# A change to a kernel

A Trainium2 kernel in raw Bass. Each change is traced through the code before it is run; then its result is given, and at the end why.

## The inputs

From the reference program:

~~~python
D_MODEL = 1024
BATCH = 1
SEQ = 512
DEPTH = 2
DEC_BATCH = 1
DEC_SEQ = 32
PAST_LEN = 256
CHUNK = 64
Q_BLOCK = 128
EPS = 1e-6
H_A = 8
A_NOPE = 64
A_ROPE = 32
A_V = 64
Q_LORA = 384
KV_LORA = 256
ROPE_THETA = 10000.0
H_B = 8
D_B = 64
H_C = 8
D_C = 64
H_IDX = 8
D_IDX = 64
TOPK_MAX = 256
NUM_BUCKETS = 32
MAX_DISTANCE = 256
N_BRANCH = 3
MIX_W = 512
D_FF = 2816
IN_SPLITS = (Q_LORA, KV_LORA, A_ROPE,
             H_B * D_B, H_B * D_B, H_B * D_B,
             H_C * D_C, D_C, D_C, H_IDX * D_IDX, D_IDX, H_IDX,
             D_MODEL, D_MODEL, D_MODEL)
IN_OFFSETS = tuple(int(o) for o in np.cumsum(IN_SPLITS)[:-1])
N_IN = int(sum(IN_SPLITS))
kernel_name = 'hybrid_mla_stickbreak_dsa_stream'
_drawn_inputs = setup_inputs
def setup_inputs(seed: int = 0) -> dict:
    key = jax.random.key(seed)
    ks = jax.random.split(key, 24)
    def nrm(k, shape, scale):
        return jax.random.normal(k, shape, jnp.float32) * scale
    def gain(k, shape):
        return 1.0 + 0.02 * jax.random.normal(k, shape, jnp.float32)
    return {
        'x_prompt': nrm(ks[0], (BATCH, SEQ, D_MODEL), 1.0),
        'x_sample': nrm(ks[1], (DEC_BATCH, DEC_SEQ, D_MODEL), 1.0),
        'cache_mla_ckv': nrm(ks[2], (DEPTH, DEC_BATCH, PAST_LEN, KV_LORA), 1.0),
        'cache_mla_krope': nrm(ks[3], (DEPTH, DEC_BATCH, PAST_LEN, A_ROPE), 1.0),
        'cache_sb_k': nrm(ks[4], (DEPTH, DEC_BATCH, PAST_LEN, H_B, D_B), 1.0),
        'cache_sb_v': nrm(ks[5], (DEPTH, DEC_BATCH, PAST_LEN, H_B, D_B), 1.0),
        'cache_dsa_k': nrm(ks[6], (DEPTH, DEC_BATCH, PAST_LEN, D_C), 1.0),
        'cache_dsa_v': nrm(ks[7], (DEPTH, DEC_BATCH, PAST_LEN, D_C), 1.0),
        'cache_dsa_kidx': nrm(ks[8], (DEPTH, DEC_BATCH, PAST_LEN, D_IDX), 1.0),
        'rel_bias': nrm(ks[9], (NUM_BUCKETS, H_C), 0.3),
        'ffn_pre_gain': gain(ks[10], (DEPTH, 2, D_MODEL)),
        'w_ffn_up': nrm(ks[11], (DEPTH, 2, D_MODEL, 2 * D_FF), D_MODEL ** -0.5),
        'w_ffn_down': nrm(ks[12], (DEPTH, 2, D_FF, D_MODEL), D_FF ** -0.5),
        'ffn_post_gain': gain(ks[13], (DEPTH, 2, D_MODEL)),
        'mix_pre_gain': gain(ks[14], (DEPTH, D_MODEL)),
        'w_in': nrm(ks[15], (DEPTH, D_MODEL, N_IN), D_MODEL ** -0.5),
        'mla_q_norm': gain(ks[16], (DEPTH, Q_LORA)),
        'w_mla_uq': nrm(ks[17], (DEPTH, Q_LORA, H_A * (A_NOPE + A_ROPE)), Q_LORA ** -0.5),
        'mla_kv_norm': gain(ks[18], (DEPTH, KV_LORA)),
        'w_mla_ukv': nrm(ks[19], (DEPTH, KV_LORA, H_A * (A_NOPE + A_V)), KV_LORA ** -0.5),
        'w_branch': nrm(ks[20], (DEPTH, N_BRANCH, MIX_W, D_MODEL), MIX_W ** -0.5),
        'w_o': nrm(ks[21], (DEPTH, D_MODEL, D_MODEL), D_MODEL ** -0.5),
        'mix_post_gain': gain(ks[22], (DEPTH, D_MODEL)),
    }
def setup_inputs(seed=0):
    import zlib
    import numpy as np
    out = dict(_drawn_inputs(seed))
    spreads = {}
    factors = {'mla_q_norm': 6.367, 'mla_kv_norm': 2.973}
    for name, (base, spread) in spreads.items():
        noise = np.random.default_rng([zlib.crc32(name.encode()), seed]).standard_normal(out[name].shape)
        drawn = base * np.exp(spread * noise) if base else spread * noise
        out[name] = __import__('jax').numpy.asarray(drawn.astype(out[name].dtype))
    for name, factor in factors.items():
        out[name] = (out[name] * factor).astype(out[name].dtype)
    return out
~~~

## The kernel

This version passes the check below. Parts that the changes do not touch are left out, as marked.

~~~python
import math
from contextlib import ExitStack
import numpy as np
import concourse.bass as bass
from concourse import mybir
F32 = mybir.dt.float32
F32R = mybir.dt.float32r
BF16 = mybir.dt.bfloat16
ALU = mybir.AluOpType
ACT = mybir.ActivationFunctionType
AX_X = mybir.AxisListType.X
P = 128
DEPTH, D, D_FF = 2, 1024, 2816
SEQ, NEW, PAST = 512, 32, 256
TOK = SEQ + NEW
HALF = TOK // 2
NKEY = SEQ + PAST + NEW
KEY_NEW = SEQ + PAST
# ... lines 19 to 23 left out
KD, KF = D // P, D_FF // P
# ... lines 25 to 30 left out
SCALE_A = (64 + 32) ** -0.5
# ... lines 32 to 35 left out
SLOT = 2048
NSLOT = 4
CH_FFN = KF + 2 * KD
CH_MIX = 48
CH_LAYER = 2 * CH_FFN + CH_MIX
assert CH_LAYER % NSLOT == 0
CH_A, CH_M, CH_B = 0, CH_FFN, CH_FFN + CH_MIX
PC_FFN = 2 * KF + 2 * KD
N_IN = 27
PC_MIX = N_IN + 48 + 8
PC_A, PC_M, PC_B = 0, PC_FFN, PC_FFN + PC_MIX
PC_LAYER = 2 * PC_FFN + PC_MIX
PIECE = 1408
T_FFN = (2 * KF + KD) // 2
T_MIX = 26
T_LAYER = 2 * T_FFN + T_MIX
T_A, T_M, T_B = 0, T_FFN, T_FFN + T_MIX
NORMS = {"pre_a": (0, 0, 8), "post_a": (1, 8, 8), "mix": (2, 16, 8), "q": (3, 24, 3), "kv": (4, 27, 2),
         "mix_post": (5, 29, 8), "pre_b": (6, 37, 8), "post_b": (7, 45, 8)}
N_NORM, N_SQ = 8, 53
LAG = 5
QUARTER = TOK // 4
SPREAD = {n: i for i, n in enumerate(("pre_a", "post_a", "mix", "mix_post", "pre_b", "post_b"))}
STEPS = [(p, s) for p in range(4) for s in range(NBLK)] + [(4, 4)]
N_STEP = len(STEPS)
N_PAIR = 10
N_HP = 4
N_BP = N_HP * NBLK
N_BU = N_BP + 3
MASK_AT = [0, 128, 384, 768, 1280]
# ... lines 66 to 72 stand in the diff
    t += [f"kA{i}" for i in range(4)] + [f"vA{i}" for i in range(4)] + ["pad"]
    return t + [f"wo{n}" for n in range(KD)]
MERGES = [(b, n) for b in (1, 0, 2) for n in range(KD)]
N_MERGE = len(MERGES)
FILLS = [[(0, 16), (16, 32), (32, 40), (40, 48), (48, 60), (60, 72)], [(0, 24), (24, 48), (48, 60), (60, 72)]] * 4
FILL = [(n, a, b) for n, spans in enumerate(FILLS) for a, b in spans]
TILES = mixer_tiles()
assert len(TILES) == 2 * T_MIX
TILE = {name: i for i, name in enumerate(TILES)}
V_CHUNKS = 4
LATE_TILES = TILES[8:12] + TILES[14:27]
# ... lines 84 to 90 left out
IN_PIECES = ([(i // 2, (i % 2) * 1024, 1024) for i in range(6)] + [(3 + i, 0, 1024) for i in range(V_CHUNKS)]
# ... lines 92 to 94 left out
PIECE_OF = {t: i for i, t in enumerate(TILES[:6])} | {t: 10 + i for i, t in enumerate(LATE_TILES)} | {f"wo{n}": N_IN + 48 + n for n in range(KD)}
V_DONE = {f"V{i}": i + 1 for i in range(V_CHUNKS - 1)}
VA_KEYS = [(0, 1), (2, 3), (4, 5), (6,)]
def build(nc, d):
    with ExitStack() as ctx:
# ... lines 100 to 103 left out
        PS = ctx.enter_context(nc.psum_tensor("PS", [P, 8, 512], F32))
        xT = sb("xT", [P, KD, TOK])
        uT_at = nc.sbuf_base
        uT = sb("uT", [P, KD, TOK])
        uT_r = nc.alloc_sbuf_tensor_at("uT_r", [P, KD, TOK], F32R, offset=uT_at)
        ring_at = nc.sbuf_base
        ring = sb("ring", [P, NSLOT, SLOT])
        ring_r = nc.alloc_sbuf_tensor_at("ring_r", [P, NSLOT, SLOT], F32R, offset=ring_at)
# ... lines 112 to 115 left out
        rstd = sb("rstd", [P, TOK])
# ... lines 117 to 127 left out
        def region_r(name, at, *shape):
            return nc.alloc_sbuf_tensor_at(name, [P, *shape], F32R, offset=arena_at + 4 * at)
# ... lines 130 to 138 left out
        u_l = region_r("u_l", 2 * KF * TOK, KD, TOK)
        piece_h = region_r("piece_h", (ARENA - 2 * PIECE) // 8 * 8, 2, PIECE)
        piece_f = region_r("piece_f", 30336, 2, 1024)
        gate_s = sq
# ... lines 143 to 148 stand in the diff
        qC = region(4832, 4, TOK)
        qB = region(7008, 4, TOK)
        kB = region(9184, 4, NKEY)
        kr = region(12384, NKEY)
        msk = arena[:, 13536:13536 + 784].bitcast(BF16)
        ckv = region(14320, KKV, NKEY)
        qI = region(15920, 4, SEQ + P)
# ... lines 156 to 164 left out
        vw_f = region(22296, SEQ + P)
# ... lines 166 to 191 left out
        merged = xT
        S = {n: sem(n) for n in (
            "consts_in", "gain_in", "table_out", "table_in", "xnew", "hready", "sq_ready", "sq_used",
            "root", "inv", "spread_first", "spread", "rstd_in", "yscaled", "cache_in", "rows_out", "y_out", "idx_done", "idx_rel", "idx_acc",
            "sel_ready", "lat_ready", "rope_step", "qr_ready", "dve_step", "act_step", "sb_done", "sb_soft",
# ... lines 197 to 203 stand in the diff
        loaded = [sem(f"slot_loaded{i}") for i in range(NSLOT)]
        blk = ctx.enter_context(nc.Block())
        def alone(eng):
            eng.nop(nofuse=True)
        def unit(u):
            return PS[:, 2 * u:2 * u + 2, :]
        def g_of(l, c):
            return gain[:, l, c:c + 1]
# ... lines 212 to 224 left out
        def turn_of(name):
            return T_M + TILE[name] // 2
# ... lines 227 to 234 left out
        def copy_probs(eng, copy, l, c, q):
# ... lines 236 to 238 left out
            tiles = key_tiles(STEPS[q][1])
# ... lines 240 to 245 left out
        def _(sp):
# ... lines 247 to 263 left out
            def ffn(l, ab, t0, c0, after):
                w0 = ab * KF
                with sp.Fori(0, 4) as i:
                    for j in range(4):
                        consumed(l, 1, t0 + i * 4 + j)
                        load(one("w_up", l, w0 + i * 4 + j + 4), 2048, c0 + j)
                for f in range(16, KF - 4):
                    consumed(l, 1, t0 + f)
                    load(one("w_up", l, w0 + f + 4), 2048, c0 + f)
                for f in range(KF - 4, KF):
                    consumed(l, 1, t0 + f)
                    load(one("w_dn", l, ab * 16 + f - KF + 4), 1408, c0 + f)
                with sp.Fori(0, 3) as i:
                    for j in range(4):
                        if j % 2 == 0:
                            consumed(l, j // 2, t0 + KF + i)
                        load(one("w_dn", l, ab * 16 + i * 4 + j + 4), 1408, c0 + KF + j)
                for j in range(4):
                    if after:
                        if j % 2 == 0:
                            consumed(l, j // 2, t0 + KF + 3)
                        after(j, c0 + KF + 12 + j)
# ... lines 286 to 317 left out
        def _(pool):
# ... lines 319 to 322 left out
            def low(l, p0, i, ch, at, n, buf=piece_m):
                pool.wait_ge(S["w_high"], l * PC_LAYER + p0 + i + 1)
                hi, w = buf[:, ch[1], 0:n].bitcast(F32), ring[:, ch[0] % NSLOT, at:at + n]
                nc.gpsimd.tensor_tensor(ring_r[:, ch[0] % NSLOT, at:at + n], w, hi, ALU.subtract).then_inc(S["w_low"], 1)
            def ffn(l, p0, c0):
                for j in range(8):
                    low(l, p0, j, (c0 + j // 2, j % 2), (j % 2) * 1024, 1024, piece_f if j < 2 else piece_h)
                with pool.Fori(0, 4) as i:
                    for j in range(8):
                        low(l, p0, i * 8 + 8 + j, (c0 + j // 2, j % 2), (j % 2) * 1024, 1024, piece_h)
                for j in range(40, 2 * KF):
                    low(l, p0, j, (c0 + j // 2, j % 2), (j % 2) * 1024, 1024, piece_h)
                for j in range(2 * KD):
                    low(l, p0, 2 * KF + j, (c0 + KF + j, j % 2), 0, PIECE, piece_h)
            for l in range(DEPTH):
                ffn(l, PC_A, CH_A)
                if l == 0:
                    pool.wait_ge(S["tab_sb"], 1)
                    pool.dma_start(d["t5"], topw_tab[0:H, :].unsqueeze(1).broadcast_to([H, P, NREL])).then_inc(S["table_out"], 16)
# ... lines 342 to 349 stand in the diff
                pool.wait_ge(S["xnew"], l * 24 + 16)
                alone(pool)
# ... lines 352 to 360 stand in the diff
                    dst = dst.rearrange("l p a b -> p (l a) b" if len(src.shape) == 3 else "l p a b -> p (l a b)")
                    pool.dma_start(dst, src).then_inc(S[out], 16)
# ... lines 363 to 373 stand in the diff
                row("s_kc", kC[0:DH, KEY_NEW:NKEY])
                row("p_vb", VB[:, 0:4, :])
                row("s_vb", VB[0:NEW, 6, :])
                row("p_vc", VC[:, 0:4, :])
                row("s_vc", VC[0:NEW, 6, :])
# ... lines 379 to 381 left out
                pool.dma_start(d["o_kr"][bass.ds(l, 1)].rearrange("l p b -> p (l b)")[:, 0:SEQ], kr[0:ROPE, 0:SEQ]).then_inc(S["rows_out"], 16)
                pool.dma_start(d["o_kr"][bass.ds(l, 1)].rearrange("l p b -> p (l b)")[:, SEQ:TOK], kr[0:ROPE, KEY_NEW:NKEY]).then_inc(S["rows_out"], 16)
# ... lines 384 to 391 left out
                def split(b, o, n):
                    for k in range(4):
                        alone(pool)
                        nc.gpsimd.tensor_copy(o_h[b][:, k, :], o[:, k, :]).then_inc(S["split"], 1)
                    for k in range(4):
                        pool.wait_ge(S["split"], l * 16 + n + k + 1)
                        nc.gpsimd.tensor_tensor(o_l[b][:, k, :], o[:, k, :], o_h[b][:, k, :].bitcast(F32), ALU.subtract).then_inc(S["split"], 1)
# ... lines 399 to 439 left out
        def _(pe):
            mm = nc.tensor.matmul
# ... lines 442 to 444 left out
            pe.sem_inc(S["root"], 1)
# ... lines 446 to 474 left out
            def spread(l, norm):
                pe.wait_ge(S["inv"], l * N_NORM + NORMS[norm][0] + 1)
                n = l * len(SPREAD) + SPREAD[norm]
                for half in range(2):
                    for bank in (6, 7):
                        j = 2 * (bank - 6) + half
                        ins = mm(PS[:, bank, QUARTER * half:QUARTER * half + QUARTER], ones[32 * j:32 * j + 1, :],
                                 root_q[32 * j:32 * j + 1, :], start=half == 0, stop=True, skip_group_check=True)
                        if half == 0:
                            ins.then_inc(S["spread_first"], 1)
                    if half == 0:
                        pe.wait_ge(S["spread_first"], 2 * n + 2)
                        alone(pe)
                ins.then_inc(S["spread"], 1)
            def square_sum(l, norm, k):
                j, q0, K = NORMS[norm]
                if k == 0 and norm != "kv":
                    pe.wait_ge(S["root"], l * N_NORM + j + 1)
                pe.wait_ge(S["sq_ready"], l * N_SQ + q0 + k + 1)
                if norm == "kv" and k == 0:
                    pe.wait_ge(S["idx_rel"], l * 32 + 34)
                if norm in SPREAD:
                    sum_quarters(sq[:, k % 2, :], k == 0, k == K - 1).then_inc(S["sq_used"], 1)
                    return
                for b in range(2):
                    ins = mm(PS[:, (6 if norm == "kv" else 4) + b, 0:HALF], ones, sq[:, (k + (norm == "kv")) % 2, HALF * b:HALF * b + HALF],
                             start=k == 0, stop=k == K - 1)
                ins.then_inc(S["sq_used"], 1)
# ... lines 503 to 510 left out
            def split_product(l, u, piece, hs, w_l, x_h, x_l, first=True, last=True, buf=piece_m):
                K = len(x_h)
                pe.wait_ge(S["w_high"], piece + 1)
                for k in range(K):
                    w = buf[:, hs, k * P:(k + 1) * P]
                    for n, x in enumerate((x_h, x_l)):
                        for b in range(2):
                            mm(PS[:, 2 * u + b, 0:HALF], w, x[k][:, HALF * b:HALF * b + HALF],
                               start=first and k == 0 and n == 0, stop=False)
                pe.wait_ge(S["w_low"], piece + 1)
                for k in range(K):
                    for b in range(2):
# ... lines 523 to 529 stand in the diff
                            before(k)
                        pe.wait_ge(S[ready[0]], ready[1] + k + 1)
                        for g in range(2):
                            if k == 0:
# ... lines 534 to 540 stand in the diff
                        spread(l, spread_at_end)
                    if k >= LAG:
                        q = k - LAG
                        for g in range(2):
# ... lines 545 to 551 stand in the diff
            def ffn(l, t0, c0, p0, pre, post, h0):
                u_h, u_lo = [uT_r[:, k, 0:TOK] for k in range(KD)], [u_l[:, k, :] for k in range(KD)]
                def up(f, ch):
                    for g in range(2):
                        open_tile(l, g, t0 + f)
                        split_product(l, g, l * PC_LAYER + p0 + f * 2 + g, g, ring_r[:, ch % NSLOT, g * 1024:g * 1024 + 1024],
                                      u_h, u_lo, buf=piece_h)
# ... lines 559 to 567 left out
                pe.wait_ge(vacated[1], l * T_LAYER + t0 + 11 + 2)
                def down(u, turn, n, ch):
                    open_tile(l, u, turn)
                    for kh in range(2):
                        if kh and u == 0:
                            pe.wait_ge(vacated[1], l * T_LAYER + t0 + KF + 2)
                        split_product(l, u, l * PC_LAYER + p0 + 2 * KF + n * 2 + kh, kh, ring_r[:, (ch + kh) % NSLOT, :],
                                      [act_h[:, 11 * kh + k, :] for k in range(11)], [act_l[:, 11 * kh + k, :] for k in range(11)],
                                      first=kh == 0, last=kh == 1, buf=piece_h)
                alone(pe)
                with pe.Fori(0, 2) as i:
                    for j in range(4):
# ... lines 580 to 588 stand in the diff
                    t = TILE[name]
                    open_tile(l, t % 2, T_M + t // 2)
                    product(t % 2, steps, **kw)
                def split_tile(name, x_h, x_l, chunk_of, at):
                    t, piece = TILE[name], PIECE_OF[name]
                    open_tile(l, t % 2, T_M + t // 2)
                    split_product(l, t % 2, l * PC_LAYER + PC_M + piece, (piece if piece < N_IN else piece - N_IN) % 2, ring_r[:, (ch + chunk_of) % NSLOT, at:at + 1024],
# ... lines 596 to 605 stand in the diff
                banks = [2 * (TILE[f"v{s // 2}"] % 2) + s % 2 for s in range(4)] + [4]
                pe.wait_ge(S["hready"], l * 24 + 16)
                for n in range(2):
                    open_tile(l, TILE[f"v{n}"] % 2, turn_of(f"v{n}"))
                for i in range(4):
                    piece = 6 + i
                    slot, at, _ = IN_PIECES[piece]
                    w_h, w_l = piece_m[:, piece % 2, :], ring_r[:, (ch + slot) % NSLOT, at:at + 1024]
                    pe.wait_ge(S["w_high"], l * PC_LAYER + PC_M + piece + 1)
# ... lines 615 to 619 left out
                    pe.wait_ge(S["w_low"], l * PC_LAYER + PC_M + piece + 1)
                    for s in range(5):
                        for kk in range(2):
                            k, n = 2 * i + kk, slice(512 * kk, 512 * kk + 512)
                            ins = mm(PS[:, banks[s], :], tokens(uT_r, k, s), w_l[:, n], start=False, stop=k == KD - 1)
                        if i == 3 and s == 1:
                            ins.then_inc(done[TILE["v0"] % 2], 1)
                    ins.then_inc(S["v_step"] if i < 3 else done[TILE["v1"] % 2], 1)
                    if i == 0:
                        pe.wait_ge(vacated[TILE["vw"] % 2], l * T_LAYER + turn_of("vw") + 3)
                        alone(pe)
                        for s in range(5):
# ... lines 632 to 637 stand in the diff
                    pe.wait_ge(S["idx_rel"], l * 32 + 2 * p + 2)
                    for e in range(2):
                        mm(PS[:, 6 + e, 0:w], qI[64 * e:64 * e + 64, h // 2, P * s:P * s + P], kI[64 * e:64 * e + 64, k0:k0 + w],
                           start=True, stop=True).then_inc(S["idx_done"], 1)
# ... lines 642 to 650 left out
                for name in ("v0", "v1", "kB2", "kB3"):
                    pe.wait_ge(vacated[TILE[name] % 2], l * T_LAYER + turn_of(name) + 3)
# ... lines 653 to 702 left out
            def tile_span(l, name, x_h, x_l, at, a, e):
                t, piece = TILE[name], l * PC_LAYER + PC_M + PIECE_OF[name]
                u, hs = t % 2, PIECE_OF[name] % 2
                w_l = ring_r[:, (CH_M + at[0]) % NSLOT, at[1]:at[1] + 1024]
# ... lines 707 to 722 left out
            def merge_span(l, m, u, a, e):
                b = MERGES[m][0]
                piece = l * PC_LAYER + PC_M + N_IN + 2 * m
                w_l = ring_r[:, (CH_M + 20 + m) % NSLOT, :]
                for i in range(a, e):
                    gate = i < 48
                    j, K = (i, KD) if gate else (i - 48, 4)
                    x_h, x_l = (uT_r, u_lm) if gate else (o_h[b], o_l[b])
# ... lines 731 to 836 left out
            def attend(l, c):
# ... lines 838 to 890 left out
                def values(q):
# ... lines 892 to 898 left out
                    tiles = key_tiles(s)
                    for hp in range(1 if s < 4 else 4):
                        for t, (_, m, at, vt) in enumerate(tiles):
                            for e in range(2):
                                h = 2 * p + e if s < 4 else 2 * hp + e
                                hv = DH * h if c == 0 else 0
                                if s < 4:
                                    cols, pt = slice(P * s, P * s + P), probT[n % 2][0:m, e, at:at + P]
                                else:
                                    i = at + NEW * (h % 4)
                                    cols, pt = slice(NEW * hp, NEW * hp + NEW), probT[n % 2][0:m, h // 4, i:i + NEW]
# ... lines 910 to 937 left out
        def _(act):
# ... lines 939 to 942 left out
            def square(l, norm, k, src, scale=1.0):
                act.wait_ge(S["sq_used"], l * N_SQ + NORMS[norm][1] + k + 1)
                b = (k + (norm == "kv")) % 2
                A(sq[:, b, :] if len(src.shape) == 2 else sq[:, b, :].rearrange("p (a b) -> p a b", a=2),
                  src, ACT.Square, scale=scale).then_inc(S["sq_ready"], 1)
            def root(l, norm, dst=rstd[:], bank=4):
                j, q0, K = NORMS[norm]
                act.wait_ge(S["sq_used"], l * N_SQ + q0 + K + 2)
                if norm in SPREAD:
                    A(root_q, PS[:, 4, 0:QUARTER], ACT.Sqrt, scale=1.0 / (K * P), bias=eps_c[:]).then_inc(S["root"], 1)
# ... lines 953 to 969 stand in the diff
            def first_high(l, c0):
                high(c0, 0, 0, 0, 1024, l, piece_f)
                high(c0, 0, 1, 1024, 1024, l, piece_f)
            def ffn(l, t0, c0, pre, post, v, following):
# ... lines 974 to 979 left out
                for k in range(KD):
                    act.wait_ge(S["xnew"], l * 24 + v * 8 + k + 1)
                    A(uT_r[:, k, 0:TOK], xT[:, k, :], ACT.Copy, scale=g_of(l, c + k)).then_inc(S["u_high"], 1)
# ... lines 983 to 1021 left out
                for n in range(KD):
# ... lines 1023 to 1025 left out
                    if n < KD - 1:
                        act.wait_ge(S["half_read"], q * KD + n + 1)
# ... lines 1028 to 1031 left out
                    square(l, post, n, unit(u)[:, :, 0:HALF])
                    A(y_f[:, n, :].rearrange("p (a b) -> p a b", a=2), unit(u)[:, :, 0:HALF], ACT.Copy).then_inc(vacated[u], 1)
                root(l, post)
            def mixer(l):
# ... lines 1036 to 1056 stand in the diff
                    u = unit_of(name) if at_hand else evac(name)
                    A(dst[:, 0:HALF], PS[:, 2 * u, 0:HALF], ACT.Copy)
                    A(dst[:, HALF:SEQ], PS[:, 2 * u + 1, 0:SEQ - HALF], ACT.Copy)
                    A(dst[:, KEY_NEW:NKEY], PS[:, 2 * u + 1, SEQ - HALF:HALF], ACT.Copy).then_inc(vacated[u], 1)
# ... lines 1061 to 1074 stand in the diff
                        to = dst[DH * e:DH * e + DH]
                        A(to[:, 0:HALF], PS[r:r + DH, 2 * u, 0:HALF], ACT.Copy)
# ... lines 1077 to 1085 stand in the diff
                vw = PS[:, 5, :].rearrange("p (s n) -> p s n", s=4)
                A(VC[:, 0:4, :], vw[:, :, 0:DH], ACT.Copy)
                A(wI[:, 0:4, :], vw[:, :, 96:96 + H], ACT.Copy)
                A(VC[:, 6, :], PS[:, 6, 0:DH], ACT.Copy)
                A(wI[:, 4, :], PS[:, 6, 96:96 + H], ACT.Copy)
                for i in range(1, 3):
                    act.wait_ge(S["v_step"], l * 3 + i + 1)
                    high_in(8 + i)
                for n in range(2):
# ... lines 1095 to 1098 left out
                    A(VB[:, 2 * n:2 * n + 2, :], unit(u), ACT.Copy).then_inc(vacated[u], 1)
# ... lines 1100 to 1209 left out
            def attend(l, c):
                dst = (qAn, qC)[c]
                def softmax(q):
# ... lines 1213 to 1217 left out
                    for e in range(2):
                        ins = A(x[:, e, 0:w], PS[:, e, 0:w] if c == 0 else x[:, e, 0:w], ACT.Exp,
                                scale=SCALE_A if c == 0 else 1.0, bias=nbias[:, b, e:e + 1], accum_out=sums[:, b, e:e + 1])
# ... lines 1221 to 1262 left out
        def _(dve):
# ... lines 1264 to 1274 left out
            halves = lambda v: v.rearrange("p (a b) -> p a b", a=2)
            def invert(l, norm, r=rstd[:]):
# ... lines 1277 to 1279 left out
                dve.wait_ge(S["inv"], l * N_NORM + j + 1)
            def rstd_of(l, norm):
                invert(l, norm, root_q)
                dve.wait_ge(S["spread"], l * len(SPREAD) + SPREAD[norm] + 1)
            def pre_norm(l, norm, v, u_f, u_lo):
                rstd_of(l, norm)
                c0 = NORMS[norm][1]
                def rest(k):
                    dve.wait_ge(S["u_high"], (l * 3 + v) * KD + k + 1)
                    V.tensor_tensor(u_lo[:, k, 0:TOK], u_f[:, k, 0:TOK], uT_r[:, k, 0:TOK].bitcast(F32), ALU.subtract).then_inc(S["hready"], 1)
                for k in range(KD):
                    V.scalar_tensor_tensor(out=halves(u_f[:, k, 0:TOK]), in0=halves(xT[:, k, :]), scalar=g_of(l, c0 + k),
                                           in1=unit(3)[:, :, 0:HALF], op0=ALU.mult, op1=ALU.mult).then_inc(S["u_norm"], 1)
                    if k:
                        rest(k - 1)
                rest(KD - 1)
            def split_input(l, pre, n_y, k):
# ... lines 1297 to 1302 stand in the diff
                    dve.wait_ge(S["sq_ready"], l * N_SQ + c0 + k + 1)
                    if k:
                        dve.wait_ge(S["sq_used"], l * N_SQ + c0 + k + 2)
                    ins = V.tensor_tensor(rstd[:], rstd[:], sq[:, k % 2, :], ALU.add) if k else V.tensor_copy(rstd[:], sq[:, 0, :])
                    ins.then_inc(S["sq_used"], 1)
                rstd_of(l, norm)
                def scale(k):
                    V.scalar_tensor_tensor(out=halves(y[:, k, :]), in0=halves(y[:, k, :]), scalar=g_of(l, c0 + k),
                                           in1=unit(3)[:, :, 0:HALF], op0=ALU.mult, op1=ALU.mult).then_inc(S["yscaled"], 1)
                def add(k):
# ... lines 1313 to 1315 left out
                    V.scalar_tensor_tensor(out=xT[:, k, :], in0=y[:, k, :], scalar=0.5 if half else 1.0, in1=xT[:, k, :],
                                           op0=ALU.mult, op1=ALU.add).then_inc(S["xnew"], 1)
# ... lines 1318 to 1335 left out
            def ffn(l, t0, pre, post, n_y, then):
                q = l * 2 + n_y // 2
                invert(l, pre, root_q)
                dve.wait_ge(S["rstd_in"], q + 1)
                def gated(f, j):
                    g, up = gate_s[:, j, :], unit(1)[:, :, 0:HALF]
                    filled(l, 0, t0 + f)
                    dve.wait_ge(vacated[1], l * T_LAYER + t0 + f + 1)
                    V.tensor_tensor(halves(g), unit(0)[:, :, 0:HALF], halves(rstd[:]), ALU.mult).then_inc(vacated[0], 1)
                    dve.wait_ge(S["silu_done"], q * KF + f + 1)
                    V.tensor_tensor(g, g, rstd[:], ALU.mult).then_inc(S["gate_step"], 1)
                    hi = act_h[:, bass.ds(f, 1)].rearrange("p o n -> p (o n)")
                    lo = act_l[:, bass.ds(f, 1)].rearrange("p o n -> p (o n)")
                    filled(l, 1, t0 + f)
                    dve.wait_ge(S["gate_step"], q * 3 * KF + f * 3 + 1)
                    V.tensor_tensor(halves(hi), halves(g), up, ALU.mult).then_inc(S["gate_step"], 1)
                    V.tensor_tensor(halves(g), halves(g), up, ALU.mult).then_inc(S["gate_step"], 1)
                    dve.wait_ge(S["gate_step"], q * 3 * KF + f * 3 + 3)
                    V.tensor_tensor(lo, g, hi.bitcast(F32), ALU.subtract).then_inc(vacated[1], 1)
                alone(dve)
                with dve.Fori(0, KF // 2) as i:
                    gated(i * 2, 0)
                    gated(i * 2 + 1, 1)
# ... lines 1359 to 1366 stand in the diff
                    a = acc[:, ACC_AT[s]:ACC_AT[s] + w]
                    for h in range(H):
                        dve.wait_ge(S["idx_rel"], l * 32 + i + 3)
                        if h == 0:
                            V.tensor_scalar(a, rel[:, i % 2, 0:w], wI[:, s, h:h + 1], None, ALU.mult).then_inc(S["idx_acc"], 1)
# ... lines 1372 to 1413 left out
                V.tensor_copy(o_h[2][:], qC).then_inc(S["split_c"], 1)
                dve.wait_ge(S["split_c"], l * 2 + 1)
                V.tensor_tensor(o_l[2][:], qC, o_h[2][:].bitcast(F32), ALU.subtract).then_inc(S["split_c"], 1)
# ... lines 1417 to 1419 left out
            def merge(l, m):
                halves = lambda v: v.rearrange("p (a b) -> p a b", a=2)
# ... lines 1422 to 1474 left out
            def branch_b(l):
# ... lines 1476 to 1480 left out
                for u in range(N_BU):
# ... lines 1482 to 1487 left out
                    if u < N_BP and u % 4 in (1, 2):
                        before = sb_s[:, :, 0:256] if u % 4 == 1 else sb_s[:, :, 896:1280]
# ... lines 1490 to 1541 left out
            for k in range(KD):
                dve.wait_ge(x_in[k], 16)
                alone(dve)
                dve.sem_inc(S["xnew"], 1)
# ... lines 1546 to 1552 stand in the diff
DVE_STEPS = (1 + 1 + 2 + sum(2 * (k // 8) - 1 + 7 for k in (TOPK, TOPK, TOPK, TOPK_S)) + 1
             + N_STEP * (1 + 2))
def t5_buckets():
    rel = np.arange(NREL) - (SEQ - 1)
# ... lines 1557 to 1582 left out
def kernel(**inputs):
# ... lines 1584 to 1587 left out
    onehot, cst, ropes = shape_constants()
    at = np.concatenate([[0], np.cumsum([384, 256, 32, 512, 512, 512, 512, 64, 64, 512, 64, 8, 1024, 1024, 1024])])
    part = {n: np.arange(at[i], at[i + 1]) for i, n in enumerate(
# ... lines 1591 to 1597 stand in the diff
    def tiles(w, n):
        k = w.shape[1]
        return w.reshape(L, k, P, n, P).transpose(0, 3, 2, 1, 4).reshape(L, n, P, k * P)
# ... lines 1601 to 1666 left out
    return tuple(np.ascontiguousarray(v) for v in (
        y[None, :SEQ], y[None, SEQ:], *group("p", slice(0, SEQ)), *group("s", slice(SEQ, TOK))))
~~~

## The check

Each version is built for the chip and then run in the instruction-level simulator with its race detector on. The run must end, and the outputs must be finite and agree with the reference within bounds. A version can fail by a data race, a semaphore race, a deadlock, NaN or inf, wrong values, a read of memory that it has not written, or a refusal by the build. The simulator fills memory that was never written with NaN and refuses most reads of bytes that still belong to an earlier tile.

## Change 1, to the kernel above

~~~diff
--- before.py
+++ after.py
@@ -66,7 +66,7 @@
 MASK_W = [128, 256, 384, 512, W_S]
 ACC_AT = {1: 1024, 2: 1280, 4: 1664, 3: 2176}
 def mixer_tiles():
-    t = ["qI0", "qI1", "kk", "qI2", "qI3", "vw", "v0", "v1"]
+    t = ["qI0", "qI1", "qI2", "qI3", "kk", "vw", "v0", "v1"]
     t += [f"qC{i}" for i in range(4)] + ["kr", "krs"] + [f"ql{i}" for i in range(KQ)] + [f"kv{i}" for i in range(KKV)]
     t += [f"qB{i}" for i in range(4)] + [f"kB{i}" for i in range(4)]
     t += [f"uq{i}" for i in range(4)] + ["qr0", "qs0", "qr1", "qs1"]
@@ -143,6 +143,8 @@
         piece_m = region_r("piece_m", ARENA - 2048, 2, 1024)
         u_norm_m = region(23448, KD, TOK)
         u_lm = region_r("u_lm", 23448, KD, TOK)
+        raw_h = region_r("raw_h", 4832, KD, TOK)
+        raw_l = region_r("raw_l", 9184, KD, TOK)
         VB = region(0, 7, 512)
         VC = region(3584, 7, DH)
         kC = region(4032, NKEY)
@@ -197,7 +199,8 @@
             "sb_sp_ready", "sb_cum", "sb_later", "sb_a_ready", "sb_pv", "sb_out", "s_done", "s_read", "bias_ready", "probs_ready",
             "pt_done", "pt_copied", "pv_done", "rinv_ready", "norm_ready", "branch_out", "t5_in01", "t5_in2", "t5_in3", "t5s_in",
             "merge_ready", "merge_step", "gate_done", "gate_out", "br_done", "br_out", "x_saved", "x_back", "init_ready", "tab_ps", "tab_sb", "u_norm", "u_high",
-            "w_high", "w_low", "half_read", "gate_step", "v_step", "split", "split_c", "vw_turned", "rows_ki", "silu_done", "ropes_in", "masks_ready")}
+            "w_high", "w_low", "half_read", "gate_step", "v_step", "split", "split_c", "vw_turned", "rows_ki", "silu_done", "ropes_in", "masks_ready",
+            "raw_high", "raw_low", "rstd_mix", "qi_scaled")}
         done = [sem("tile_done0"), sem("tile_done1")]
         vacated = [sem("tile_vacated0"), sem("tile_vacated1")]
         x_in = [sem(f"x_in{k}") for k in range(KD)]
@@ -342,8 +345,8 @@
                 def lows(a, b):
                     for i in range(a, b):
                         ch, at, n = IN_PIECES[i]
-                        low(l, PC_M, i, (CH_M + ch, i % 2), at, n, piece_f if i < 2 else piece_m)
-                lows(0, 2)
+                        low(l, PC_M, i, (CH_M + ch, i % 2), at, n, piece_f if i in (0, 1, 4, 5) else piece_m)
+                lows(0, 4)
                 def cached(dst, name):
                     pool.dma_start(dst, d[name][bass.ds(l, 1)].rearrange(
                         "l p a b -> p (l a) b" if len(dst.shape) == 3 else "l p a b -> p (l a b)")).then_inc(S["cache_in"], 16)
@@ -352,9 +355,7 @@
                 cached(kI[:, SEQ:KEY_NEW], "c_kidx")
                 cached(kC[:, SEQ:KEY_NEW], "c_dsk")
                 cached(VC[:, 4:6, :], "c_dsv")
-                cached(kB[:, :, SEQ:KEY_NEW], "c_sbk")
                 cached(VB[:, 4:6, :], "c_sbv")
-                cached(kr[:, SEQ:KEY_NEW], "c_kr")
                 cached(ckv[:, :, SEQ:KEY_NEW], "c_ckv")
                 def row(name, src, out="rows_out"):
                     dst = d[name][bass.ds(l, 1)]
@@ -363,11 +364,16 @@
                 def evacuated(name):
                     pool.wait_ge(vacated[TILE[name] % 2], l * T_LAYER + turn_of(name) + 3)
                     alone(pool)
-                lows(2, 5)
+                lows(4, 5)
+                pool.wait_ge(done[1], l * T_LAYER + turn_of("qI3") + 1)
+                alone(pool)
+                cached(kB[:, :, SEQ:KEY_NEW], "c_sbk")
+                cached(kr[:, SEQ:KEY_NEW], "c_kr")
+                lows(5, 7)
                 evacuated("kk")
                 row("p_ki", kI[0:DH, 0:SEQ], "rows_ki")
                 row("s_ki", kI[0:DH, KEY_NEW:NKEY], "rows_ki")
-                lows(5, 12)
+                lows(7, 12)
                 evacuated("v0")
                 evacuated("v1")
                 row("p_kc", kC[0:DH, 0:SEQ])
@@ -523,7 +529,48 @@
                         ins = mm(PS[:, 2 * u + b, 0:HALF], w_l[:, k * P:(k + 1) * P], x_h[k][:, HALF * b:HALF * b + HALF],
                                  start=False, stop=last and k == K - 1)
                 ins.then_inc(done[u] if last else S["half_read"], 1)
-            def first_pair(l, piece, w_l, x_h, x_l, ready, buf, before=None, spread_at_end=None):
+            def opening(l, piece, high, low, x_h, x_l, ready_h, ready_l, norm, early):
+                tiles = [(0, (0, 1)), (1, (0, 1))] + [(2, (1,))] * early
+                def part(g, b, w, x, k, start, stop):
+                    return mm(PS[:, 2 * g + b, 0:HALF], w[:, k * P:k * P + P], x[k][:, HALF * b:HALF * b + HALF], start=start, stop=stop)
+                for k in range(KD + LAG):
+                    if k < KD:
+                        pe.wait_ge(S[ready_h[0]], ready_h[1] + k + 1)
+                        for g, spans in tiles:
+                            if k == 0:
+                                pe.wait_ge(S["w_high"], piece + g + 1)
+                            for b in spans:
+                                part(g, b, high[g], x_h, k, k == 0, False)
+                        square_sum(l, norm, k)
+                        pe.wait_ge(S[ready_l[0]], ready_l[1] + k + 1)
+                        for g, spans in tiles:
+                            for b in spans:
+                                part(g, b, high[g], x_l, k, False, False)
+                    if k == KD + LAG - 2:
+                        pe.wait_ge(S["tab_sb"], 1)
+                        spread(l, norm)
+                    if k >= LAG:
+                        q = k - LAG
+                        for g, spans in tiles:
+                            if q == 0:
+                                pe.wait_ge(S["w_low"], piece + g + 1)
+                            for b in spans:
+                                ins = part(g, b, low[g], x_h, q, False, q == KD - 1)
+                            if q == KD - 1 and g < 2:
+                                ins.then_inc(done[g], 1)
+                rest = (0,) if early else (0, 1)
+                pe.wait_ge(S["root"], l * N_NORM + NORMS[norm][0] + 2)
+                pe.wait_ge(S["w_high"], piece + 3)
+                for k in range(KD):
+                    for n, x in enumerate((x_h, x_l)):
+                        for b in rest:
+                            part(2, b, high[2], x, k, k == 0 and n == 0, False)
+                pe.wait_ge(S["w_low"], piece + 3)
+                for k in range(KD):
+                    for b in rest:
+                        ins = part(2, b, low[2], x_h, k, False, k == KD - 1)
+                ins.then_inc(done[0], 1)
+            def first_pair(l, piece, w_l, x_h, x_l, ready, buf, before=None, spread_at_end=None, units=(0, 1)):
                 for k in range(KD + LAG):
                     if k < KD:
                         if before:
@@ -534,7 +581,7 @@
                                 pe.wait_ge(S["w_high"], piece + g + 1)
                             for n, x in enumerate((x_h, x_l)):
                                 for b in range(2):
-                                    mm(PS[:, 2 * g + b, 0:HALF], buf[:, g, k * P:(k + 1) * P], x[k][:, HALF * b:HALF * b + HALF],
+                                    mm(PS[:, 2 * units[g] + b, 0:HALF], buf[:, g, k * P:(k + 1) * P], x[k][:, HALF * b:HALF * b + HALF],
                                        start=k == 0 and n == 0, stop=False)
                     if k == KD + LAG - 2 and spread_at_end:
                         pe.wait_ge(S["tab_sb"], 1)
@@ -545,7 +592,7 @@
                             if q == 0:
                                 pe.wait_ge(S["w_low"], piece + g + 1)
                             for b in range(2):
-                                ins = mm(PS[:, 2 * g + b, 0:HALF], w_l[g][:, q * P:(q + 1) * P], x_h[q][:, HALF * b:HALF * b + HALF],
+                                ins = mm(PS[:, 2 * units[g] + b, 0:HALF], w_l[g][:, q * P:(q + 1) * P], x_h[q][:, HALF * b:HALF * b + HALF],
                                          start=False, stop=q == KD - 1)
                             if q == KD - 1:
                                 ins.then_inc(done[g], 1)
@@ -580,9 +627,6 @@
                         down(j % 2, t0 + KF + j // 2 + i * 2, i * 4 + j, c0 + KF + 2 * j)
                 sum_partitions(l, post)
             def mixer(l):
-                for k in range(KD):
-                    square_sum(l, "mix", k)
-                spread(l, "mix")
                 ch = CH_M
                 u_h, u_lo = [uT_r[:, k, :] for k in range(KD)], [u_lm[:, k, :] for k in range(KD)]
                 def tile(name, steps, **kw):
@@ -596,10 +640,15 @@
                                   x_h, x_l)
                 for g in range(2):
                     open_tile(l, g, T_M)
-                first_pair(l, l * PC_LAYER + PC_M, [ring_r[:, ch % NSLOT, g * 1024:g * 1024 + 1024] for g in range(2)], u_h, u_lo, ("hready", l * 24 + 8),
-                           piece_f)
-                for i in range(2, 6):
-                    split_tile(TILES[i], u_h, u_lo, IN_PIECES[i][0], IN_PIECES[i][1])
+                r_h, r_l = [raw_h[:, k, :] for k in range(KD)], [raw_l[:, k, :] for k in range(KD)]
+                opening(l, l * PC_LAYER + PC_M, (piece_f[:, 0, :], piece_f[:, 1, :], piece_m[:, 0, :]),
+                        (ring_r[:, ch % NSLOT, 0:1024], ring_r[:, ch % NSLOT, 1024:2048], ring_r[:, (ch + 1) % NSLOT, 0:1024]),
+                        r_h, r_l, ("raw_high", l * KD), ("raw_low", l * KD), "mix", True)
+                split_tile("qI3", r_h, r_l, IN_PIECES[3][0], IN_PIECES[3][1])
+                for name in ("qI0", "qI2"):
+                    pe.wait_ge(vacated[0], l * T_LAYER + turn_of(name) + 3)
+                first_pair(l, l * PC_LAYER + PC_M + 4, [ring_r[:, (ch + 2) % NSLOT, g * 1024:g * 1024 + 1024] for g in range(2)], u_h, u_lo,
+                           ("hready", l * 24 + 8), piece_f, units=(0, 2))
                 def tokens(x, k, s):
                     at = P * s if s < 4 else TOK - P
                     return x[:, k, at:at + P]
@@ -632,6 +681,7 @@
                             ins = nc.tensor.transpose(PS[:, 5 + s // 4, P * (s % 4):P * (s % 4) + P], vw_f[:, P * s:P * s + P], ident)
                         ins.then_inc(S["vw_turned"], 1)
                 pe.wait_ge(S["cache_in"], (l * N_CACHE + N_CACHE) * 16)
+                pe.wait_ge(S["qi_scaled"], l * 5 + 5)
                 for p in range(16):
                     s, h = 1 + p // 4, 2 * (p % 4)
                     k0, w = keys(s)
@@ -953,17 +1003,8 @@
                     return
                 A(dst.rearrange("p (a b) -> p a b", a=2), PS[:, bank:bank + 2, 0:HALF], ACT.Sqrt, scale=1.0 / (K * P),
                   bias=eps_c[:]).then_inc(S["root"], 1)
-            def pre_norm(l, norm, v):
-                for k in range(KD):
-                    act.wait_ge(S["xnew"], l * 24 + v * 8 + k + 1)
-                    square(l, norm, k, xT[:, k, :])
-                root(l, norm)
             def filled(l, u, turn):
                 act.wait_ge(done[u], l * T_LAYER + turn + 1)
-            def high_input(l, u):
-                for k in range(KD):
-                    act.wait_ge(S["u_norm"], l * KD + k + 1)
-                    A(uT_r[:, k, :], u[:, k, :], ACT.Copy).then_inc(S["u_high"], 1)
             def high(ch, i, hs, at, n, l, buf=piece_m):
                 act.wait_ge(loaded[ch % NSLOT], (l * (CH_LAYER // NSLOT) + ch // NSLOT + i + 1) * 16)
                 A(buf[:, hs, 0:n], ring[:, ch % NSLOT, at:at + n], ACT.Copy).then_inc(S["w_high"], 1)
@@ -1036,21 +1077,29 @@
                 def high_in(i):
                     if i < N_IN:
                         ch, at, n = IN_PIECES[i]
-                        high(CH_M + ch, 0, i % 2, at, n, l)
+                        high(CH_M + ch, 0, i % 2, at, n, l, piece_f if i in (4, 5) else piece_m)
                     elif N_IN + 48 <= i < N_IN + 48 + KD:
                         ch, at, n = OUT_PIECES[i - N_IN - 48]
                         high(CH_M + ch, 0, (i - N_IN) % 2, at, n, l)
                 high_in(2)
                 high_in(3)
-                pre_norm(l, "mix", 1)
-                high_input(l, u_norm_m)
+                for k in range(KD):
+                    act.wait_ge(S["xnew"], l * 24 + 8 + k + 1)
+                    A(raw_h[:, k, :], xT[:, k, :], ACT.Copy, scale=g_of(l, NORMS["mix"][1] + k)).then_inc(S["raw_high"], 1)
+                    square(l, "mix", k, xT[:, k, :])
+                root(l, "mix")
+                act.wait_ge(S["spread"], l * len(SPREAD) + SPREAD["mix"] + 1)
+                A(rstd[:].rearrange("p (a b) -> p a b", a=2), unit(3)[:, :, 0:HALF], ACT.Copy).then_inc(S["rstd_mix"], 1)
+                def high_input(k):
+                    act.wait_ge(S["u_norm"], l * KD + k + 1)
+                    A(uT_r[:, k, :], u_norm_m[:, k, :], ACT.Copy).then_inc(S["u_high"], 1)
                 def unit_of(name):
                     return TILE[name] % 2
                 def evac(name):
                     t = TILE[name]
                     u = t % 2
                     filled(l, u, T_M + t // 2)
-                    if name in PIECE_OF and PIECE_OF[name] > 1:
+                    if name in PIECE_OF and PIECE_OF[name] > 3:
                         high_in(PIECE_OF[name] + 2)
                     return u
                 def to_keys(name, dst, at_hand=False):
@@ -1061,14 +1110,24 @@
                 def to_queries(name, dst, scale=1.0, at_hand=False):
                     u = unit_of(name) if at_hand else evac(name)
                     A(dst.rearrange("p (a b) -> p a b", a=2), unit(u)[:, :, 0:HALF], ACT.Copy, scale=scale).then_inc(vacated[u], 1)
-                def to_blocks(name, dst):
-                    u = evac(name)
+                def to_blocks(name, dst, u):
+                    e = evac(name)
                     A(dst[:, 0:HALF], PS[:, 2 * u, 0:HALF], ACT.Copy)
                     A(dst[:, HALF:SEQ], PS[:, 2 * u + 1, 0:SEQ - HALF], ACT.Copy)
                     A(dst[:, SEQ:SEQ + P].rearrange("p (a b) -> p a b", a=4),
-                      PS[:, 2 * u + 1, SEQ - HALF:HALF].unsqueeze(1).broadcast_to([P, 4, NEW]), ACT.Copy).then_inc(vacated[u], 1)
-                to_blocks("qI0", qI[:, 0, :])
-                to_blocks("qI1", qI[:, 1, :])
+                      PS[:, 2 * u + 1, SEQ - HALF:HALF].unsqueeze(1).broadcast_to([P, 4, NEW]), ACT.Copy).then_inc(vacated[e], 1)
+                high_input(0)
+                to_blocks("qI1", qI[:, 1, :], 1)
+                high_input(1)
+                to_blocks("qI0", qI[:, 0, :], 0)
+                high_in(4)
+                high_input(2)
+                high_in(5)
+                high_input(3)
+                to_blocks("qI2", qI[:, 2, :], 2)
+                for k in range(4, KD):
+                    high_input(k)
+                to_blocks("qI3", qI[:, 3, :], 1)
                 u = evac("kk")
                 for r, dst in ((0, kI), (DH, kC)):
                     for e in range(2):
@@ -1077,9 +1136,7 @@
                         A(to[:, HALF:SEQ], PS[r:r + DH, 2 * u + 1, 0:SEQ - HALF], ACT.Copy)
                         ins = A(to[:, KEY_NEW:NKEY], PS[r:r + DH, 2 * u + 1, SEQ - HALF:HALF], ACT.Copy)
                 ins.then_inc(vacated[u], 1)
-                to_blocks("qI2", qI[:, 2, :])
-                to_blocks("qI3", qI[:, 3, :])
-                to_blocks("vw", vw_f)
+                to_blocks("vw", vw_f, 2)
                 act.wait_ge(S["v_step"], l * 3 + 1)
                 high_in(8)
                 act.wait_ge(S["vw_turned"], l + 1)
@@ -1297,6 +1354,10 @@
                 dve.wait_ge(S["u_high"], (l * 3 + n_y) * KD + k + 1)
                 V.scalar_tensor_tensor(out=u_l[:, k, :], in0=xT[:, k, :], scalar=g_of(l, NORMS[pre][1] + k),
                                        in1=uT_r[:, k, 0:TOK].bitcast(F32), op0=ALU.mult, op1=ALU.subtract).then_inc(S["hready"], 1)
+            def split_raw(l, k):
+                dve.wait_ge(S["raw_high"], l * KD + k + 1)
+                V.scalar_tensor_tensor(out=raw_l[:, k, :], in0=xT[:, k, :], scalar=g_of(l, NORMS["mix"][1] + k),
+                                       in1=raw_h[:, k, :].bitcast(F32), op0=ALU.mult, op1=ALU.subtract).then_inc(S["raw_low"], 1)
             def post_norm(l, norm, y, half, n_y, then=None):
                 c0 = NORMS[norm][1]
                 for k in range(KD - 1):
@@ -1359,8 +1420,17 @@
                 post_norm(l, post, y_f, True, n_y, then)
             def mixer(l):
                 pre_norm(l, "mix", 1, u_norm_m, u_lm)
+                dve.wait_ge(done[1], l * T_LAYER + turn_of("qI3") + 1)
                 for dst, src in ((ident_b, ident), (sb_mask_b, sb_mask), (chunk_mask_b, chunk_mask)):
                     V.tensor_copy(dst[:], src).then_inc(S["masks_ready"], 1)
+                dve.wait_ge(S["rstd_mix"], l + 1)
+                dve.wait_ge(vacated[0], l * T_LAYER + turn_of("qI2") + 3)
+                dve.wait_ge(vacated[1], l * T_LAYER + turn_of("qI3") + 3)
+                x = qI[:, :, 0:SEQ]
+                V.tensor_tensor(x, x, rstd[:, 0:SEQ].unsqueeze(1).broadcast_to([P, 4, SEQ]), ALU.mult).then_inc(S["qi_scaled"], 1)
+                for i in range(4):
+                    x = qI[:, i, SEQ:SEQ + P].rearrange("p (a b) -> p a b", a=4)
+                    V.tensor_tensor(x, x, rstd[:, SEQ:TOK].unsqueeze(1).broadcast_to([P, 4, NEW]), ALU.mult).then_inc(S["qi_scaled"], 1)
                 i = 0
                 for s in range(1, 5):
                     w = MASK_W[s]
@@ -1546,7 +1616,7 @@
                 split_input(0, "pre_a", 0, k)
             for l in range(DEPTH):
                 count[0] = 0
-                ffn(l, T_A, "pre_a", "post_a", 0, None)
+                ffn(l, T_A, "pre_a", "post_a", 0, lambda k: split_raw(l, k))
                 mixer(l)
                 ffn(l, T_B, "pre_b", "post_b", 2, (lambda k: split_input(l + 1, "pre_a", 0, k)) if l + 1 < DEPTH else None)
                 assert count[0] == per, count[0]
@@ -1591,7 +1661,7 @@
         ["ql", "kv", "kr", "qb", "kb", "vb", "qc", "kc", "vc", "qi", "ki", "wi", "ga", "gb", "gc"])}
     swap = np.concatenate([np.arange(16, 32), np.arange(16)])
     none = np.full(P, at[-1])
-    cols = np.concatenate([part["qi"][:256], part["ki"], part["kc"], part["qi"][256:], part["vc"], part["kr"], part["wi"], none[:24],
+    cols = np.concatenate([part["qi"], part["ki"], part["kc"], part["vc"], part["kr"], part["wi"], none[:24],
                            part["qc"], part["ql"], part["kv"], part["qb"], part["kb"], none])
     w_in = a["w_in"].reshape(L, KD, P, -1)
     w_in = np.concatenate([w_in, np.zeros((L, KD, P, 1), np.float32)], axis=3)
~~~

### Trace

1. The hunks, in order.
 - `mixer_tiles`: new order qI0, qI1, qI2, qI3, kk, vw, v0, v1.
 - Regions `raw_h` at 4832 and `raw_l` at 9184, each KD*TOK = 4352 words.
 - Semaphores raw_high, raw_low, rstd_mix, qi_scaled.
 - Pool: `lows` buffers and spans; the c_sbk and c_kr loads move behind `done[1]`.
 - PE: new `opening`; `first_pair` gains `units`; mixer head rewritten; `qi_scaled` wait.
 - Act: `pre_norm` and the old `high_input` go; new raw copies, `rstd` copy, `to_blocks(name, dst, u)`, new order.
 - DVE: `split_raw`, mask wait, qI scaling; `ffn` A gets a `then`.
 - Host: column order.

2. Tile numbers: qI0=0, qI1=1, qI2=2, qI3=3, kk=4, vw=5, v0=6, v1=7. Turns T_M+0: qI0/qI1, +1: qI2/qI3, +2: kk/vw, +3: v0/v1. Host columns: qi 512, ki 64, kc 64, then vc, kr, wi, pad. This gives four qI tiles, kk = ki then kc, and vw = 64+32+8+24 = 128. The order agrees with `TILES`, and vw keeps wI at column 96.

3. raw_l covers 9184..13536, that is kB (3200 words, to 12384), kr (808 to 13192) and the words behind it, whose use is not printed; msk begins at 13536, so the end is exact. kI is not in the printed regions; kC 4032 + 808 = 4840 overlaps raw_h by 8 words. NKEY = 512+256+32 = 800, so kC ends at 4832 and kr at 13184. The overlap closes; ckv at 14320 and qI at 15920 stay outside.

4. Overlap with FFN data: during ffn A's post norm, `raw_l` is written by `split_raw` and `raw_h` by act. The FFN arena holds act_h at 0 and act_l up to 2*KF*TOK = 23936, then u_l at 23936. Both raw regions lie inside act_h, 0..11968, and the start of act_l. These are read only by the down matmuls. Act's raw copy waits `xnew` l*24+8+k+1, which follows `add`, hence the post norm sums of every down tile, hence all down matmuls. `split_raw` waits raw_high. The order follows through xnew.

5. y_f's position is left out. If y_f overlapped raw_h, `add(k)` would read y_f[k+1] while raw_h[k] is written. qI, ckv and `u_norm_m` at 23448 lie elsewhere. The deciding line is not printed, so no fault rests on it.

6. xnew count: `add(k)` increments once per k, and `then(k)` is called presumably after it, as `split_input` is used. `split_raw` reads xT[k], which the same engine wrote. raw_high at l*KD+k+1 implies act waited on xnew for that k, so the DVE write had completed. Act's wait orders the read-after-write transitively.

7. piece_f lies at 30336, 2048 words, to 32384; u_norm_m covers 23448..27800. In ffn A `first_high` writes piece_f and presumably the same for the mixer pieces 0 and 1. Pieces 4 and 5 reuse piece_f: act `high_in(4)` comes after `evac("qI0")`, which waits done[0] at turn T_M, and after `evac("qI1")`, done[1]. Those fire on the last low part of g=0 and g=1. All high[0] and high[1] reads precede them. Pool's lows 0 and 1 also read piece_f, but PE waited w_low for both before those matmuls. Piece_f is free.

8. piece_m halves: pieces 2 and 3 go to halves 0 and 1 by `high_in(2)` and `high_in(3)`. w_high order on act: 0, 1, 2, 3, 4, 5. Then `evac("kk")` and vw: PIECE_OF kk=4 >3, so `high_in(6)` into half 0; vw=5, `high_in(7)` into half 1. Piece 2's reader is the tail of `opening`, complete at done[0] turn 1, which `to_blocks("qI2")` waited. Piece 3's reader is qI3, waited before `evac("kk")`. Both close, and the order 0..7 stays monotone. piece_m begins at ARENA-2048; whether it meets piece_h or piece_f tails is as before.

9. Pool order: lows 0..3, then 4, then the `done[1]` wait for turn qI3, then caches, then 5, 6. Pieces 4 and 5 are in chunk 2, which needs ring slots that load independently. PE's qI3 needs low of 3 only; the pool wait on qI3 precedes low 5. No cycle there. Low 4 needs high 4, which needs act past qI0/qI1 of `opening`, which needs lows 0 and 1, and w_low 3 only in its tail. Low 2 comes before low 4. No cycle.

10. The semaphore value: `done[1] >= l*T_LAYER + turn_of("qI3") + 1`. T_M+1+1 is the count after turn T_M+1 of unit 1. Caches into kB and kr then overwrite raw_l, after qI3's last matmul. Matmuls complete in order per the Trainium skill (TensorE page), so `opening`'s raw_l reads are done. vacated form is turn+3 = two initial increments plus turn+1; consistent with `evacuated`.

11. cache_in count: seven `cached` calls before and after, order changed. The printed wait `(l*N_CACHE+N_CACHE)*16` is on the total. No other wait on it is printed.

12. PSUM banks in `opening`: tiles g=0 banks 0,1; g=1 banks 2,3; g=2 bank 5 only. `square_sum` for mix uses `sum_quarters`, and root reads PS[:,4]. So bank 4 holds the sums and bank 5 is free for b=1, while b=0 (bank 4) waits root l*N_NORM+2+2. That count is one start plus j+1 roots. The mix root has then read bank 4. spread uses banks 6,7. `spread` waits S["inv"], DVE's `invert` after root; issued at k = KD+LAG-2 = 11, after square 7. No cycle.

13. Bank 5 and the previous use: the post_a norm used bank 4 sums and spread 6,7; the FFN units are 0 and 1. Bank 5 for kv sums is read before branch work ends. qI2 uses unit 2 with no `open_tile`, but signals done[0] turn T_M+1. Bank 5 is vacated by evac qI2, vacated[0] = T_M+1 count.

14. qI3 by `split_tile`: t=3, open_tile on unit 1 waits vacated[1] for turn T_M+1, that is act's `to_blocks("qI1")`. Piece 3 gives half 1, and IN_PIECES[3] is slot 1, offset 1024. Right. Act's `to_blocks("qI1")` comes after `high_input(0)`, waiting u_norm from DVE's `pre_norm`. `pre_norm` needs spread and `rstd_of`, both ahead of `done`. No cycle.

15. kk and vw: `first_pair` units (0, 2), waits vacated[0] for turn qI0 and qI2. vacated[0] >= T_M+1+3 is after qI2's evacuation of unit 2. kk to unit 0 and vw to unit 2; done[0], done[1] each once. `done[1]` order: qI3 then vw. `to_blocks("vw", vw_f, 2)` reads banks 4,5 and increments vacated[1]. kk: `u = evac` = 0, banks 0,1. Matches.

16. v tiles follow: v0 is tile 6, v1 tile 7. `banks` = 0,1,2,3,4. Unit 1 for v1: `open_tile(l, 1, T_M+3)` waits vacated[1] for vw, so everything on bank 4 is clear before bank 4 is started. vw_turned transposes write banks 5,6, after the wait for vw's vacated. Unit 3's bank 6 holds the spread, read by DVE `pre_norm` and act's rstd copy before.

17. Is rstd written while read? DVE post_norm of ffn A uses rstd as a square accumulator; its last reader is PE's quarter sum, before root. Act's copy comes after the mix root, so later. DVE and act both read unit 3 banks 6,7: act copies `unit(3)[:, :, 0:HALF]` after `spread`, and DVE's `pre_norm` multiplies with `unit(3)` after the same `spread` count.

18. Does anything order these two reads? The act copy waits only `spread`; DVE `rstd_of` waits inv and `spread` and starts at once. The PSUM page of the Trainium skill says ScalarE read with VectorE read of one bank and quadrant collides, reads against reads included. Does DVE wait rstd_mix first? `dve.wait_ge(S["rstd_mix"], l + 1)` stands after `pre_norm` and the mask copies. Act's copy has no wait on u_norm. `pre_norm`'s first instruction on unit(3) is ordered against act's copy by nothing: `high_input(0)` waits u_norm only after the copy.

19. Does the chip rule count as the check's race? The list names a PSUM bank conflict among data races. Both engines are released by the same `spread` increment, so overlap is near certain in both layers. Does another line hold one back? DVE's preceding work is `invert`, which PE's `spread` itself waits for, so DVE is idle there; act's preceding `root` is likewise complete. The suspicion stands.

20. Remaining: qI scaling waits both vacated counts and writes qI; PE waits qi_scaled 5. Scaling raw products by rstd[token] equals normalizing first, and `rstd` entries are in token order. u_norm_m and u_lm share 23448: `rest(k)` is ordered by u_high as before. With `pre_norm` waiting u_high inside k, act supplies `high_input` 0,1.. interleaved with qI evacuations, needing only `opening`'s output and pieces 4,5, all independent of DVE. No deadlock. uT_r is free, as ffn up matmuls ended earlier.

21. Forecast: counts, buffers and host order hold. The met fault is the unordered pair of act's rstd copy and DVE's first `pre_norm` multiply on banks 6 and 7, starting on one `spread` increment. If the check does not treat two reads of a bank as a conflict, the rest points to a pass; the check's wording and the Trainium skill make the conflict the likelier first failure.

Verdict before the run: it fails with a data race (chance of passing: 42 in 100).

### Result

The version failed with a data race.

~~~text
PsumBankConflict: PSUM bank conflict (core 0): Activation READ(PS) and the earlier DVE READ(PS) both use PSUM bank 6, partitions 0-31, and nothing orders them: the earlier instruction is DVE instruction #155 and engine Activation is only synchronized with DVE instructions through #153.
Prior Instruction I-20199 : DVE TensorScalarPtr out=[dt.float32@arena_set+23992:[[35400, 128], [1, 544]]] in=[dt.float32@xT_set+544:[[4352, 128], [1, 544]], dt.float32@gain_set+17:[[106, 128], [1, 1]], dt.float32@PS_set+3072:[[4096, 128], [512, 2], [1, 272]]] op0=AluOpType.mult reverse0=False op1=AluOpType.mult reverse1=False apply_transpose=False is_tensor_scalar_addr=False is_scalar_tensor_tensor=True is_tensor_tensor_scan=False negate_second_output=False  update:S[u_norm]++1
Current Instruction I-17180 : ACT Activation wait:S[spread]>=3 out=[dt.float32@rstd_set:[[544, 128], [1, 544]]] in=[dt.float32@PS_set+3072:[[4096, 128], [512, 2], [1, 272]], 0, 1, 0] func=ActivationFunctionType.Copy  update:S[rstd_mix]++1
~~~

## Trying a fix

Steps 18 and 19 found it: Activation I-17180, released by `spread` >= 3, and DVE I-20199 both read bank 6 unordered. A repair makes `pre_norm` wait `rstd_mix` after `rstd_of`; earlier, the wait would block `invert`, and act waiting for all `u_norm` would deadlock on `u_high`.

~~~diff
--- before.py
+++ after.py
@@ -1342,4 +1342,5 @@
                 rstd_of(l, norm)
                 c0 = NORMS[norm][1]
+                dve.wait_ge(S["rstd_mix"], l + 1)
                 def rest(k):
                     dve.wait_ge(S["u_high"], (l * 3 + v) * KD + k + 1)
~~~

The copy's own completion now releases every DVE multiply on banks 6 and 7. The copy needs only `root` and `spread`, and `invert` still precedes the wait, so no cycle arises. `u_norm` advances by eight a layer, which points to `pre_norm` serving the mixer alone. The remaining risk is a second fault in the reused arena regions or left-out waits; buffers and tile counts otherwise recount correctly. Chance of passing: 83 in 100.

The patched version passed the check.

In the run the check finds no conflict on banks 6 and 7 and no second fault behind it; the patched version was not run on a chip. The wait cures the fault and gives up only the overlap of ScalarE's copy with VectorE's multiplies. The later `rstd_mix` wait in VectorE's `mixer` is redundant. That `pre_norm` serves only the mixer was inferred from the `u_norm` counts.

## Why change 1 failed

The deciding rule is the message's: two reads by different engines of one bank and quadrant need an order. The Trainium skill's PSUM page agrees, counting ScalarE read with VectorE read as a collision. Before the change the head of the mixer had VectorE alone reading `unit(3)` after `spread`; the copy into `rstd` added the second reader. On a chip, likely harm (not run): that page gives status 1004 and mostly wrong read data.

The trace in hindsight. Steps 17 to 19 decided it: same banks, same `spread` count, no wait between, reads against reads colliding. The pair named is the k = 1 multiply (output 23448 + 544 = 23992, gain column 16 + 1 = 17), while step 21 put it at the "first `pre_norm` multiply"; the missing order is the same for both.

False: step 4, "read only by the down matmuls": `gated` also reads `hi.bitcast(F32)` from `act_h`, harmlessly, since it runs on VectorE ahead of `add`. Step 3, "808 to 13192": `NKEY` is 800, so `kr` ends at 13184, and "kC 4032 + 808 = 4840 overlaps raw_h by 8 words" falls with it, since `kC` ends at 4832; that step itself later says both. Step 5, "`add(k)` would read y_f[k+1]": `add(k)` reads `y[:, k, :]`, and it is `add(k+1)` that reads the next one; the step rests nothing on it. Step 8, "Piece 2's reader is the tail of `opening`": the loop of `opening` reads it too, for g = 2; the tail is the last reader, so the order holds. Step 9, "w_low 3 only in its tail": with `early` true, `tiles` holds g = 2, so the loop of `opening` already waits `piece + 3` at q = 0; low 2 precedes low 4 on Pool, so there is still no cycle. Step 13, "Bank 5 for kv sums": `square_sum` puts the kv sums in banks 6 and 7; the q norm is the one in banks 4 and 5. Step 19, "The list names a PSUM bank conflict among data races": the printed check names only a data race, and it is the run that shows a bank conflict reported as one. Step 20, "all independent of DVE": `opening` waits `raw_low` and `inv`, both from VectorE ahead of `pre_norm`'s multiplies, so still no deadlock follows.

Steps 5, 10, 14, 16 and 17 lean on unprinted lines (`y_f`, `open_tile`, initial counts, the quarter sum). The patched version, which leaves those parts alone and passes, settles those doubts for the simulator.

To carry over. When a change adds an access to a PSUM bank and quadrant that another engine also reads or writes, look for what orders the two, since even two reads conflict; waiting for the same semaphore count does not order them.
